# A change to a kernel

A Trainium2 kernel in Tile. Each change is traced through the code before it is run; then its result is given, and at the end why.

## The inputs

From the reference program:

~~~python
D_MODEL = 2048
BATCH = 1
SEQ = 512
DEPTH = 2
HEAD_DIM = 128
N_HEADS_A = D_MODEL // HEAD_DIM
N_KV_A = 4
ROT_DIM = HEAD_DIM // 4
IDX_HEADS = 16
IDX_DIM = 64
IDX_ROT = IDX_DIM // 4
TOPK_MAX = 256
N_HEADS_B = D_MODEL // HEAD_DIM
N_KV_B = 4
BLOCK_Q = 128
PLE_DIM = 256
ROPE_THETA = 500000.0
LN_EPS = 1e-5
N_A_LAYERS = DEPTH // 2
N_B_LAYERS = DEPTH - N_A_LAYERS
ALPHA = (2.0 * DEPTH) ** 0.25
BETA = (8.0 * DEPTH) ** -0.25
WIDTH_A = N_HEADS_A * HEAD_DIM
KVW_A = N_KV_A * HEAD_DIM
SPLITS_A = tuple(int(c) for c in np.cumsum([WIDTH_A, KVW_A, KVW_A, WIDTH_A, IDX_HEADS * IDX_DIM, IDX_DIM]))
COLS_A = WIDTH_A + 2 * KVW_A + WIDTH_A + IDX_HEADS * IDX_DIM + IDX_DIM + IDX_HEADS
WIDTH_B = N_HEADS_B * HEAD_DIM
KVW_B = N_KV_B * HEAD_DIM
kernel_name = "yoco_dsa_stickbreaking_deepnorm_ple"
_drawn_inputs = setup_inputs
def setup_inputs(seed: int = 0) -> dict:
    key = jax.random.key(seed)
    ks = jax.random.split(key, 12)
    nrm = jax.random.normal
    x = nrm(ks[0], (BATCH, SEQ, D_MODEL), jnp.float32)
    p = nrm(ks[1], (DEPTH, BATCH, SEQ, PLE_DIM), jnp.float32)
    positions = jnp.broadcast_to(jnp.arange(SEQ, dtype=jnp.int32)[None, :], (BATCH, SEQ))
    w_in_a = nrm(ks[2], (N_A_LAYERS, D_MODEL, COLS_A), jnp.float32) * D_MODEL ** -0.5
    w_o_a = nrm(ks[3], (N_A_LAYERS, WIDTH_A, D_MODEL), jnp.float32) * (WIDTH_A ** -0.5 * BETA)
    w_kv_b = nrm(ks[4], (D_MODEL, 2 * KVW_B), jnp.float32) * D_MODEL ** -0.5
    w_in_b = nrm(ks[5], (N_B_LAYERS, D_MODEL, 2 * WIDTH_B), jnp.float32) * D_MODEL ** -0.5
    w_o_b = nrm(ks[6], (N_B_LAYERS, WIDTH_B, D_MODEL), jnp.float32) * (WIDTH_B ** -0.5 * BETA)
    ln_g = 1.0 + 0.02 * nrm(ks[7], (DEPTH, D_MODEL), jnp.float32)
    ln_b = 0.02 * nrm(ks[8], (DEPTH, D_MODEL), jnp.float32)
    w_ple = nrm(ks[9], (DEPTH, PLE_DIM, D_MODEL), jnp.float32) * PLE_DIM ** -0.5
    w_ple_gate = nrm(ks[10], (DEPTH, D_MODEL, D_MODEL), jnp.float32) * D_MODEL ** -0.5
    return {"x": x, "p": p, "positions": positions, "w_in_a": w_in_a, "w_o_a": w_o_a,
            "w_kv_b": w_kv_b, "w_in_b": w_in_b, "w_o_b": w_o_b, "ln_g": ln_g, "ln_b": ln_b,
            "w_ple": w_ple, "w_ple_gate": w_ple_gate}
def setup_inputs(seed=0):
    import zlib
    import numpy as np
    out = dict(_drawn_inputs(seed))
    spreads = {}
    factors = {}
    for name, (base, spread) in spreads.items():
        noise = np.random.default_rng([zlib.crc32(name.encode()), seed]).standard_normal(out[name].shape)
        drawn = base * np.exp(spread * noise) if base else spread * noise
        out[name] = __import__('jax').numpy.asarray(drawn.astype(out[name].dtype))
    for name, factor in factors.items():
        out[name] = (out[name] * factor).astype(out[name].dtype)
    return out
~~~

## The kernel

This version passes the check below. Parts that the changes do not touch are left out, as marked.

~~~python
import math
from collections import deque
from contextlib import ExitStack
import concourse.bass as bass
import concourse.tile as tile
from concourse import mybir
from concourse._compat import with_exitstack
from concourse.masks import make_identity
F32 = mybir.dt.float32
F32R = mybir.dt.float32r
I32 = mybir.dt.int32
AF = mybir.ActivationFunctionType
# ... lines 13 to 15 left out
T = 512
H = T // 2
D = 2048
NK = D // 128
NSEL = 128
ALPHA = 4.0 ** 0.25
# ... lines 22 to 31 left out
TWO_PI_PARTS = []
# ... lines 33 to 37 left out
def run(gen):
    for _ in gen:
        pass
def steps(gen, n):
    for _ in range(n):
        next(gen, None)
# ... lines 44 to 75 left out
):
    nc = tc.nc
    pe = nc.tensor
    pinned = [False]
# ... lines 80 to 101 left out
    top = ctx.enter_context(tc.tile_pool(name="top", bufs=1))
    ctx.enter_context(tc.tile_pool(name="edge", bufs=1, side="right")).tile([128, 24], F32, name="edge")
    dram = ctx.enter_context(tc.tile_pool(name="dram", bufs=1, space=DRAM))
    psum = ctx.enter_context(tc.tile_pool(name="psum", bufs=1, space=PSUM))
    ctx.enter_context(tc.manual_schedule(engines={nc.tensor.engine}))
    def bank(i, name="ps"):
        return psum.tile([128, 512], F32, name=name, tag=f"bank{i}")
    def split(hi, lo, src, eng=dve):
        act.activation(hi, src, AF.Copy)
        eng.tensor_tensor(lo, src, hi.bitcast(F32), ALU.subtract)
# ... lines 112 to 122 left out
    F = [top.tile([128, 4, T], F32, name=f"f{c}") for c in range(4)]
    def fblock(n):
        return F[n // 4][:, n % 4]
# ... lines 126 to 131 left out
    def plain(kb):
        return XH[kb], XL[kb]
    units = []
    def add_job(src, c0, n=512, nk=NK, strassen=False):
        if n <= 128:
            units.extend((src.rearrange("(k p) n -> p k n", p=128)[:, k : k + 8, c0 : c0 + n],) for k in (0, 8))
            return
        step = nk // 2
        for k in range(step):
            a, b = (k, k + step) if strassen else (2 * k, 2 * k + 1)
            units.append((src, a, b, c0, n))
# ... lines 143 to 148 left out
    def next_raw():
        while sent[0] < len(units) and len(raws) < (6 if homes and sent[0] in kv_units else 3):
# ... lines 151 to 154 left out
                raw = top.tile([128, 2, 512], F32, name="raw", tag="raw", bufs=3)
# ... lines 156 to 163 left out
            else:
                src, a, b, c0, n = unit
                rows = src.rearrange("(k p) n -> p k n", p=128)
# ... lines 167 to 183 left out
    class Ahead:
        def __init__(self, items, n):
            self.items, self.n, self.waiting, self.rest = items, n, deque(), 0
        def prime(self):
            while len(self.waiting) < self.n:
                it = next(self.items, None)
                if it is None:
                    break
                self.waiting.append(it)
            return self
        def __next__(self):
            self.prime()
            if self.rest:
                self.rest -= 1
                return self.waiting.popleft()
            it = next(self.items, None)
            if it is not None:
                self.waiting.append(it)
            return self.waiting.popleft()
    class Fed:
# ... lines 204 to 206 left out
        def push(self):
            it = next(self.items, None)
            if it is not None:
                self.count += 1
                self.waiting.append(it)
        def __next__(self):
            return self.waiting.popleft()
    def weight_parts():
        return tuple(top.tile([128, 512], F32R, name=n, tag=n, bufs=3) for n in ("wh", "wl"))
    def plain_items(jobs):
        for n, nk in jobs:
            if n <= 128:
                for k in range(0, nk, 4):
                    if k % 8 == 0:
                        raw = next_raw()
                    parts = weight_parts()
                    four = [w[:, : 4 * n].rearrange("p (k n) -> p k n", k=4) for w in parts]
# ... lines 224 to 232 left out
    def first_items():
        for k2 in range(NK // 2):
# ... lines 235 to 246 left out
            for c in range(2):
# ... lines 248 to 250 left out
                for a in range(2):
                    wh, wl = weight_parts()
                    if k2 == c == 0:
                        cuts = ((NSEL, T), (0, H), (H, T)) if a == 0 else ((0, T),) * 2
                        for n, (lo, hi) in enumerate(cuts):
                            parts, src = (plain(a), x) if n == 0 else ((wh, wl), raw)
                            hp, lp = (part[:, lo:hi] for part in parts)
# ... lines 258 to 261 left out
                            dve.tensor_tensor(lp, src[:, a, lo:hi], hp.bitcast(F32), ALU.subtract)
                    else:
                        split(wh, wl, raw[:, a])
                    yield wh, wl
    def plain_stream(*jobs):
        return Ahead(plain_items(jobs), 2)
    def gemm_w(items, get, banks, n=512, order=range(NK)):
        for i, kb in enumerate(order):
            wh, wl = next(items)
            x = get(kb)
            for j, out in enumerate(banks):
                a, b = j * 128, min(n, (j + 1) * 128)
                mm3(out[: b - a], (wh[:, a:b], wl[:, a:b]), x, i == 0, i == len(order) - 1)
                yield
    PAIRED = [(c, k) for k in range(4) for c in (0, 1)] + [(c, k) for c in (0, 1) for k in range(4, 8)]
    def gemm_two(items, get, two):
        for c, k2 in PAIRED:
            for kb in (2 * k2, 2 * k2 + 1):
                wh, wl = next(items)
                for j, out in enumerate(two[c]):
                    a, b = j * 128, (j + 1) * 128
                    mm3(out, (wh[:, a:b], wl[:, a:b]), get(kb), kb == 0, kb == NK - 1)
                    yield
    def gemm_close(items, out):
        for kb in range(NK):
            wh, wl = (w[:, :128] for w in next(items))
            x = plain(kb)
            if kb < NK - 1:
                mm3(out, (wh, wl), x, kb == 0, kb == NK - 2)
                yield
                continue
            for t in (slice(0, H), slice(H, T)):
                xh, xl = (part[:, t] for part in x)
# ... lines 295 to 298 left out
    def gemm_x(items, get, banks):
        for kb in range(NK):
            w = next(items)
            xh, xl = get(kb)
            for t, out in enumerate(banks):
                s = slice(t * 128, (t + 1) * 128)
                mm3(out, (xh[:, s], xl[:, s]), w, kb == 0, kb == NK - 1)
                yield
    bg = deque()
    def paced(fn, *args):
        was, pinned[0] = pinned[0], True
        fn(*args)
        pinned[0] = was
    def strictly(fn, *args):
        was, pinned[0] = pinned[0], 2
        fn(*args)
        pinned[0] = was
    def one():
        paced(bg.popleft())
    def pumped_at(gen, when):
        for i, _ in enumerate(gen):
            if bg and i in when:
                one()
            yield
    def pumped(gen, every=1):
        for i, _ in enumerate(gen):
            if bg and i % every == 0:
                one()
            yield
# ... lines 328 to 342 stand in the diff
        ready = prepare(units[0])
        for u, n in enumerate(units, 1):
            q, two, st = ready or prepare(units[u - 1])
            s1, s2, s3, s4 = (st[:, :, i] for i in range(4))
            dve.tensor_tensor(s2, s1, two[1], ALU.subtract)
            dve.tensor_tensor(s4, two[3], s2, ALU.subtract)
            rows = n // 256
            for j in range(rows):
                wh = top.tile([128, 512], F32R, name="wh", tag="wh", bufs=3)
                wl = top.tile([128, 512], F32R, name="wl", tag="wl", bufs=3)
                sh = wp.tile([128, 4, 128], F32R, name="sh", tag="sh", bufs=3)
                sl = wp.tile([128, 4, 128], F32R, name="sl", tag="sl", bufs=3)
                qh, ql = (w.rearrange("p (b c) -> p b c", b=4)[:, 0:3] for w in (wh, wl))
                split(qh, ql, q[:, 1:4, j * 128 : (j + 1) * 128])
                split(sh, sl, st[:, j])
# ... lines 358 to 365 stand in the diff
        def temp():
            made[0] += 1
            return temps[made[0] % len(temps)]
        def parts(src):
            made[1] += 1
            if made[1] in (3, 5):
                pair = room[0].pop()
            elif made[1] < 5 or made[1] % 2 == 0:
                pair = weight_parts()
            else:
                pair = [
                    room[1].tile([128, 4, 128], F32R, name=n, tag=n, bufs=3).rearrange("p a n -> p (a n)")
                    for n in ("sh", "sl")
                ]
            split(*pair, src)
            return pair
        for k in range(8):
            raw = next_raw()
            for a in range(2):
                yield parts(raw[:, a])
        for _ in range(2):
            st = room[1].tile([128, 4 * H], F32, name="st", tag="st", bufs=2)
            temps.extend(st[:, n * T : (n + 1) * T] for n in range(2))
        for k in range(8):
            raw = next_raw()
            s3 = temp()
            dve.tensor_tensor(s3, raw[:, 0], raw[:, 1], ALU.subtract)
            yield parts(raw[:, 0])
            yield parts(s3)
        def sums():
            r0 = next_raw()
            r1 = next_raw()
            s1, s2, s4 = temp(), temp(), temp()
            dve.tensor_tensor(s1, r0[:, 1], r1[:, 1], ALU.add)
            dve.tensor_tensor(s2, s1, r0[:, 0], ALU.subtract)
            dve.tensor_tensor(s4, r1[:, 0], s2, ALU.subtract)
            return s2, s1, s4
        temps.extend(F[1][:, n] for n in (2, 3))
        ready = sums()
        for k in range(8):
            three = ready
            for n, src in enumerate(three):
                if n == 2 and k < 7:
                    ready = sums()
                yield parts(src)
    def gemm_quarters(items, products):
        for k in range(NK // 2):
            for get, outs in products:
                pinned[0] = True
                w = next(items)
                pinned[0] = False
                h, l = get(k)
                for j, out in enumerate(outs):
                    s = slice(j * 128, (j + 1) * 128)
                    mm3(out, (h[:, s], l[:, s]), w, k == 0, k == NK // 2 - 1)
                    yield
    def product_banks(first):
        return [bank((first + i) % 8, f"m{i}").rearrange("p (j t) -> p j t", j=2) for i in range(7)]
    def gemm_s(items, C3, M):
# ... lines 425 to 430 stand in the diff
                pinned[0] = True
                a11, a22, a12, s1, s2, s3, s4 = next(items)
                pinned[0] = False
                terms = ((a11, b11), (a12, b21), (s2, t2), (s3, t3), (s1, t1), (s4, b22), (a22, t4))
                for i, (a, b) in enumerate(terms):
                    first, final = (j == 0, j == 1) if rows == 2 else (i % 2 == 0, i % 2 == 1 or i == 6)
                    mm3(M[i][:, j], a, b, k == 0 and first, k == NK // 2 - 1 and final)
                    yield
    def quarter(x, i, j0=0, rows=2):
        j = j0 + rows * (i % 2 == 0)
        t = H * (i in (1, 2))
        return x[:, j : j + rows, t : t + H]
    def combine(wp, M, dst):
        m1, m2, m6, m7, m5, m3, m4 = M
        u = wp.tile([128, 2, H], F32, name="u", tag="u", bufs=1)[:, : m1.shape[1]]
        c11, c22, c12, c21 = (dst(i) for i in range(4))
        pinned[0] = True
        act.activation(u, m1, AF.Copy)
        act.activation(c21, m7, AF.Copy)
        act.activation(c22, m5, AF.Copy)
        dve.tensor_tensor(c11, m2, u, ALU.add)
        dve.tensor_tensor(u, m6, u, ALU.add)
        pinned[0] = False
        def onto(c):
            dve.tensor_tensor(c, c, u, ALU.add)
        paced(dve.tensor_tensor, c12, m3, c22, ALU.add)
        return [
            lambda: dve.tensor_tensor(c22, c22, c21, ALU.add),
# ... lines 459 to 464 stand in the diff
        c11, c22, c12, c21 = (dst(i) for i in range(4))
        pinned[0] = True
        act.activation(u, m1, AF.Copy)
        for out, a, b, op in (
            (c11, m2, u, ALU.add),
            (u, m6, u, ALU.add),
            (c21, m7, u, ALU.add),
            (c22, m5, c21, ALU.add),
            (c12, m5, u, ALU.add),
            (c12, m3, c12, ALU.add),
            (c21, c21, m4, ALU.subtract),
        ):
            last = dve.tensor_tensor(out, a, b, op)
        pinned[0] = False
        return last.ins
    def build_plain(k):
        for n in (k, k + 8):
            split(*plain(n), fblock(n))
    def stream_sums(k, tf, t1, C3):
        x0, x1 = fblock(k), fblock(k + 8)
        b21, b22 = x1[:, 0:H], x1[:, H:T]
        def sums():
            dve.tensor_tensor(t1, x0[:, H:T], x0[:, 0:H], ALU.subtract)
            dve.tensor_tensor(tf[:, 1], b22, x0[:, H:T], ALU.subtract)
            dve.tensor_tensor(tf[:, 0], b22, t1, ALU.subtract)
            dve.tensor_tensor(tf[:, 2], tf[:, 0], b21, ALU.subtract)
# ... lines 491 to 515 stand in the diff
        spots.extend(big[:, 2 * n : 2 * n + 2].rearrange("p a t -> p (a t)") for n in range(3 * k))
        return [(big[:, n : n + 3], big[:, n + 3 : n + 6]) for n in range(0, 6 * k, 6)]
    PAIRS = [n for k in range(8) for n in (k, k + 8)]
    for k in range(8):
        units.append((xT, 2 * k, 2 * k + 1, 0, T))
        units.extend((w_in_a, 2 * k, 2 * k + 1, c, 512) for c in (C_IQ, C_K))
    add_job(w_in_a, C_IK, 80)
    add_job(w_in_a, C_IQ + 512)
    add_job(w_in_a, C_V)
    for g in range(4):
        add_job(w_in_a, C_Q + g * 512)
    for g in range(4):
        add_job(w_in_a, C_G + g * 512)
    PARTS = [512, 512, 512, 256, 256]
    LAST_PARTS = [512, 512, 512, 256, 128, 128]
    BLOCKS = (
        ((0, 1, 2, 3), (8, 9, 10, 11), (4, 5, 12, 13), (6, 14), (7, 15)),
        ((0, 1, 2, 3), (4, 5, 6, 7), (8, 9, 10, 11), (12, 13), (14,), (15,)),
    )
    def add_parts(src, parts, first=0):
# ... lines 536 to 543 stand in the diff
        units.extend((w_ple_gate[layer], 2 * k, 2 * k + 1, BLOCKS[layer][c][0] * 128, 512) for c, k in PAIRED)
        if layer:
            add_parts(w_ple_gate[layer], LAST_PARTS, 2)
        else:
            for i in (2, 3, 4):
                add_job(w_ple_gate[layer], (BLOCKS[layer][i][0] * 128,), PARTS[i], strassen=i == 4)
    add_finish(0, w_o_a)
    kv_rows = w_kv_b.rearrange("(k p) (a n) -> k p a n", p=128, a=2)
    for k in (*range(8, NK), *range(8), *PAIRS):
        kv_units.add(len(units))
        units.append((kv_rows[k],))
    for g in range(4):
        add_job(w_in_b, g * 512, strassen=True)
    x2 = dram.tile([D, T], F32, name="x2")
    for k in (4, 5, 6, None, 7, None, 0, 1, 2, 3):
        if k is None:
            first = 4 * (units[-1][1] == 14)
            units.append((x2.rearrange("(k p) t -> p k t", p=128)[:, first : first + 4, H:T],))
        else:
            units.append((w_in_b, 2 * k, 2 * k + 1, D, 512))
    for g in range(1, 4):
        add_job(w_in_b, D + g * 512)
    add_finish(1, w_o_b)
    def rope_tables(wk, Ct, St, inv, sgn, posf):
# ... lines 568 to 571 left out
        reduce = [
            lambda part=part: dve.scalar_tensor_tensor(ang, kk, -part, ang, ALU.mult, ALU.add) for part in TWO_PI_PARTS
        ]
        last = [
            lambda: dve.tensor_scalar(ang, ang, lim, -lim, ALU.min, ALU.max),
            lambda: act.activation(St, ang, AF.Sin, scale=sgn),
            lambda: act.activation(kk, ang, AF.Sin, scale=0.5),
            lambda: dve.tensor_tensor(Ct, kk, kk, ALU.mult),
            lambda: dve.tensor_scalar(Ct, Ct, -2.0, 1.0, ALU.mult, ALU.add),
        ]
        return [
            lambda: dve.tensor_scalar(ang, posf, inv, None, ALU.mult),
            lambda: dve.tensor_scalar(kk, ang, 1.0 / (2.0 * math.pi), None, ALU.mult),
            lambda: dve.tensor_scalar(kk, kk, magic, None, ALU.add),
            lambda: dve.tensor_scalar(kk, kk, -magic, None, ALU.add),
# ... lines 587 to 590 left out
    def spare(name, first=4):
        spin[0] = (spin[0] + 1) % 3
        return bank(first + spin[0], name)
    def mm_banks(name):
        return [bank(j, name) for j in range(4)]
    ss = tc.tile_pool
    pa_ = ExitStack()
    pa = pa_.enter_context(ss(name="pa", bufs=1))
    am = [pa.tile([128, 128 * (i + 1)], F32, name=f"am{i}") for i in range(4)]
    pq_ = ExitStack()
    pq = pq_.enter_context(ss(name="pq", bufs=1))
    Cq = pq.tile([128, T], F32, name="Cq")
    Sq = pq.tile([128, T], F32, name="Sq")
    def all_items():
        yield from first_items()
        yield from plain_items([(80, NK), *[(512, NK)] * 10])
    items = Ahead(all_items(), 2)
    pi_ = ExitStack()
    ip = pi_.enter_context(ss(name="pi", bufs=1, side="right"))
# ... lines 610 to 664 left out
    banks = late_banks((4, 5, 6, 7))
    kbanks = mm_banks("k")
    gemm = first_pair((banks, kbanks))
    steps(gemm, 48)
    gemm = pumped(gemm, 2)
# ... lines 670 to 677 left out
    ps = bank(4, "ik")
    run(pumped(gemm_w(items, plain, [ps], 80)))
    drain()
# ... lines 681 to 692 left out
    banks = late_banks(range(4))
    gemm = gemm_w(items, late_plain, banks)
# ... lines 695 to 703 left out
    def index_scores():
        for i in range(1, 4):
            w = 128 * (i + 1)
            for h in range(16):
                ps = spare("isc", 0)
                st = stacks[h][:, (i - 1) * 128 : i * 128]
# ... lines 710 to 724 left out
    banks = [bank(b, "v") for b in (4, 5, 6, 7)]
    interleave(index_scores(), 48, pumped(gemm_x(items, plain, banks)), 40, lead=22)
    drain()
# ... lines 728 to 739 left out
    def rope(heads, packed):
# ... lines 741 to 745 left out
        def back(h):
            rows = slice(32 * h, 32 * h + 32)
# ... lines 748 to 751 left out
        bg.append(lambda g=g: split(*K[g], KF[g]))
# ... lines 753 to 767 left out
        bg.append(lambda i=i: bg.extendleft(reversed(topk(i))))
# ... lines 769 to 771 left out
        banks = [bank(b + 4 * (g % 2), "q") for b in range(4)]
# ... lines 773 to 780 left out
    drain()
    Q = split_queries(0)
    for piece in pieces:
        piece()
    pq_.close()
    pb_ = ExitStack()
    pb = pb_.enter_context(ss(name="pb", bufs=1))
    def attend(g, Q):
        d = slice(g * 128, (g + 1) * 128)
        P = {}
        def scores(i):
# ... lines 792 to 795 left out
            for h in range(4):
                ps = spare("s")
                mm3(ps[:, :w], [q[:, s] for q in Q[h]], [k[:, :w] for k in K[g]], True, True)
                p = P[i][:, h, :w]
                mx, nm, rs, ri = (sm[:, h, j : j + 1] for j in range(4))
                dve.tensor_tensor_reduce(p, ps[:, :w], am[i], 1.0, GONE, ALU.add, ALU.max, mx)
                dve.tensor_scalar(nm, mx, -HSCALE, None, ALU.mult)
                act.activation(p, p, AF.Exp, bias=nm, scale=HSCALE, accum_out=rs)
                dve.reciprocal(ri, rs)
                dve.tensor_scalar(p, p, ri, None, ALU.mult)
                yield
        def apply(i):
            po = bank(7, "o")
            ready = []
            def values(kb, parts):
                mm3(po, [v[:, d] for v in V[kb]], parts, kb == 0, kb == i)
            for kb in range(i + 1):
# ... lines 813 to 815 left out
                parts = tuple(pb.tile([128, 512], F32R, name=f"p{x}", tag=f"p{x}", bufs=2) for x in "hl")
                split(*parts, pt)
# ... lines 818 to 821 left out
                ready.append((kb, parts))
            values(*ready.pop())
            act.activation(F[g][:, :, i * 128 : (i + 1) * 128], po.rearrange("p (h q) -> p h q", h=4), AF.Copy)
            yield
        yield from scores(0)
        for i in range(4):
            following = scores(i + 1) if i < 3 else iter(())
            if i == 0:
                for _ in range(2):
                    next(following)
                    yield
            yield from merge(following, apply(i))
    for g in range(4):
        banks = mm_banks("g")
        interleave(attend(g, Q), 36, gemm_w(items, plain, banks), 50 - 6 * (g == 0), lead=8 + 6 * (g == 0))
        if g < 3:
            Q = split_queries(g + 1)
        for h in range(4):
            sg = pb.tile([128, T], F32, name="sg", tag="sg", bufs=3)
            act.activation(sg, banks[h], AF.Silu)
            dve.tensor_tensor(F[g][:, h], F[g][:, h], sg, ALU.mult)
    pb_.close()
    pkv_.close()
    pa_.close()
    kv_room = []
# ... lines 847 to 865 stand in the diff
            return parts
        def total(parts, b, between):
            h, l = parts
            ps = bank(b, "sum")
            pe.matmul(ps, neg, h, start=True, stop=False)
            steps(between, 1)
            pe.matmul(ps, neg, l, start=False, stop=True)
            return ps
        def square(n):
            if n == 0:
                act.activation(Qs, fblock(n), AF.Square)
                return
            sq = lp.tile([128, T], F32, name="sq", tag="sq", bufs=2)
# ... lines 879 to 936 stand in the diff
        for j, b in enumerate(banks):
            bg.append(lambda n=12 + j, b=b: onto(n, b))
            bg.append(lambda n=12 + j: moments(n))
        banks, gemm = gemm_part(wo, 3, 256, (2, 3), 2)
        steps(gemm, 28)
        raw = next_raw()
        PT = []
        for a in range(2):
            h, l = (lp.tile([128, T], F32R, name=f"pt{x}{a}") for x in "hl")
            split(h, l, raw[:, a])
            PT.append((h, l))
        pitems = plain_stream(*[(512, 2)] * 4).prime()
        run(gemm)
        drain()
        act.activation(cen, cen, AF.Copy, scale=0.25)
# ... lines 952 to 959 stand in the diff
        def embed(c, where):
            banks = [bank(b, "pe") for b in where]
            yield from gemm_w(pitems, PT.__getitem__, banks, order=range(2))
            for j in range(4):
                act.activation(E[4 * c + j], banks[j], AF.Copy)
        run(embed(0, (4, 5, 6, 7)))
        second = embed(1, (0, 1, 2, 3))
        steps(second, 2)
        yps = total(s_parts, 4, second)
        dm, va, sd = S, Qs, cen
        steps(second, 2)
        qps = total(q_parts, 5, second)
        dve.scalar_tensor_tensor(dm, yps, -1.0 / D, cen, ALU.mult, ALU.subtract)
        dve.tensor_tensor(va, dm, dm, ALU.mult)
        dve.scalar_tensor_tensor(va, qps, -1.0 / D, va, ALU.mult, ALU.subtract)
        variance = dve.tensor_scalar(va, va, 1.0e-5, None, ALU.add)
        act.activation(rs, va, AF.Abs_reciprocal_sqrt)
# ... lines 977 to 983 stand in the diff
        run(embed(2, (6, 7, 0, 1)))
        fourth = embed(3, (2, 3, 4, 5))
        steps(fourth, 4)
        parts = LAST_PARTS if layer else PARTS
        gitems = plain_stream(*[(n, NK) for n in parts]).prime()
        def scaled(n):
            dve.tensor_tensor(fblock(n), fblock(n), rs, ALU.mult)
# ... lines 991 to 997 stand in the diff
            act.activation(hi, y, AF.Identity, **affine)
            act.activation(y, y, AF.Identity, **affine)
            dve.tensor_tensor(lo, y, hi.bitcast(F32), ALU.subtract)
        scaled(0)
        scaled(1)
        normalise(0)
        steps(fourth, 2)
        paced(normalise, 1)
        run(fourth)
        two = [[bank(b, f"g{c}") for b in where] for c, where in enumerate(((6, 7, 0, 1), (2, 3, 4, 5)))]
        gemm = gemm_two(gitems, plain, two)
        steps(gemm, 4)
        for k in range(2, NK):
            paced(normalise, k)
# ... lines 1012 to 1017 stand in the diff
            places = deque((S, rs))
            if not layer:
                kv_room.append([[ep.tile([128, T], F32R, name=f"e{x}{n}") for x in "hl"] for n in range(2)])
            def gated(n, b, t=slice(0, T)):
                if layer:
                    sg = ep.tile([128, T], F32, name="sg", tag="sg", bufs=4)[:, t]
                else:
                    places.rotate(1)
                    sg = places[0]
                act.activation(sg, b[:, t], AF.Sigmoid)
                dve.tensor_tensor(sg, sg, E[n][:, t], ALU.mult)
                dve.tensor_tensor(fblock(n)[:, t], fblock(n)[:, t], sg, ALU.add)
            def store(n, k, t=slice(0, T)):
                rows = last[n * 128 : (n + k) * 128, t].rearrange("(j p) t -> p j t", p=128)
                nc.sync.dma_start(rows, F[n // 4][:, n % 4 : n % 4 + k, t])
            def close(n, b):
                for t in (slice(0, H), slice(H, T)):
                    gated(n, b, t)
                    store(n, 1, t)
            banks = two[0]
            plan = list(zip(parts[1:], ((2, 3, 4, 5), (6, 7, 0, 1), (4, 5), (2, 3)))) + [(0, ())]
            if layer:
                plan[3:] = [(128, (0,)), (128, (1,)), (0, ())]
            for c, (n, where) in enumerate(plan):
                part = BLOCKS[layer][c]
                for j, b in enumerate(banks):
                    if len(banks) == 1:
                        bg.append(lambda n=part[j], b=b: close(n, b))
                        continue
                    bg.append(lambda n=part[j], b=b: gated(n, b))
                    if j % 2 and part[j - 1] + 1 == part[j]:
                        bg.append(lambda n=part[j - 1]: store(n, 2))
                    elif j % 2:
                        bg.extend(lambda n=n: store(n, 1) for n in part)
                bg.extend(early.get(c, ()))
                if not n:
                    break
                if c:
                    banks = [bank(b, "g") for b in where]
                    order = range(NK) if layer or c < 3 else PAIRS
                    gemm = gemm_close(gitems, banks[0]) if where == (1,) else gemm_w(gitems, plain, banks, n, order)
                else:
                    banks = two[1]
                gemm = pumped(gemm, 4 if n == 512 else 2)
                if c == 3:
                    steps(gemm, 14 if layer else 6)
                    ahead(gemm)
                run(gemm)
                drain()
            drain()
        fp_.close()
    kitems = Ahead(kv_items(kv_room), 2)
    pc_ = ExitStack()
    TF, T1, C3 = [], [], []
    shared = []
    def first_sums(E8):
        shared.extend(E8)
        for k in (4, 3):
            C3.extend(c3_tiles(pc_.enter_context(tc.tile_pool(name=f"pc{k}", bufs=1)), k))
        flat, first = (e.rearrange("p n t -> p (n t)") for e in E8)
        TF.extend(flat[:, n : n + 3 * H].rearrange("p (i t) -> p i t", i=3) for n in (0, 2 * T))
        T1.extend(first[:, n * H : (n + 1) * H] for n in range(8))
        return {c: [piece for k in ks for piece in sums_of(k)] for c, ks in ((1, range(4)), (2, (4, 5)), (3, (6,)))}
    def half_build(n, first):
        t = slice(first, first + H)
# ... lines 1083 to 1115 left out
    C3.extend(c3_tiles(pc_.enter_context(tc.tile_pool(name="pc1", bufs=1)), 1))
# ... lines 1117 to 1125 left out
        act.activation(qh, src, AF.Copy, scale=HSCALE)
        dve.scalar_tensor_tensor(ql, src, HSCALE, qh.bitcast(F32), ALU.mult, ALU.subtract)
    with tc.tile_pool(name="sp", bufs=1) as sp:
# ... lines 1129 to 1135 left out
        c11, c12, c21, c22 = Kf[:, 0:2], Kf[:, 2:4], Vf[:, 0:2], Vf[:, 2:4]
# ... lines 1137 to 1146 left out
        items = kitems
        items.n, items.rest = 6, 2
        paced(items.prime)
        items.n = 4
# ... lines 1151 to 1157 left out
        m2, m4 = pair(5, "m2"), pair(7, "m4")
# ... lines 1159 to 1175 left out
        m1, m7 = pair(1, "m1"), pair(3, "m7")
# ... lines 1177 to 1185 left out
        m6, m5, m3 = pair(5, "m6"), pair(7, "m5"), pair(1, "m3")
        gemm = gemm_quarters(items, ((summed(0), m6), (half(0, H), m5), (half(8, H), m3)))
        steps(gemm, 42)
        pinned[0] = True
        items = strassen_stream([512] * 4, sp).prime()
        pinned[0] = False
# ... lines 1192 to 1202 left out
        def turn_keys(g):
            s = slice(g * 128, (g + 1) * 128)
            ps = bank(1, "kt")
# ... lines 1206 to 1208 left out
        for n, dst in enumerate(F):
            M = product_banks(3 - n)
# ... lines 1211 to 1217 left out
            drain()
# ... lines 1219 to 1247 left out
    class Sticks:
# ... lines 1249 to 1278 left out
        def high(self, u):
            i, kb = self.units[u]
            z, sp = self.state[u]
            if kb < i:
                total = self.total.pop(i)
                if kb % 2:
                    dve.tensor_tensor(sp[0:1], sp[0:1], total[0:1], ALU.add)
                else:
                    rows = slice(96, 128)
# ... lines 1288 to 1290 left out
            if kb:
                rows = self.totals(kb)
                self.total[i, kb] = px.tile([128, 512], F32, name="t", tag="t", bufs=3)
# ... lines 1294 to 1300 left out
        def weights(self, u):
# ... lines 1302 to 1307 left out
            if kb:
                rows = self.totals(kb)
                total = self.total[i] = self.total.pop((i, kb))
# ... lines 1311 to 1389 left out
    banks = mm_banks("g")
    items = Fed(items)
    gemm = gate_first(banks)
# ... lines 1393 to 1403 left out
    for g in range(4):
# ... lines 1405 to 1416 left out
        def close(h):
            sg = work()
            act.activation(sg, banks[h], AF.Silu)
            dve.tensor_tensor(F[g][:, h], F[g][:, h], sg, ALU.mult)
# ... lines 1421 to 1434 left out
def kernel(x, p, positions, w_in_a, w_o_a, w_kv_b, w_in_b, w_o_b, ln_g, ln_b, w_ple, w_ple_gate):
# ... lines 1436 to 1452 left out
    ln = np.stack([np.asarray(ln_g), np.asarray(ln_b)]).reshape(2, 2, NK, 128)
    order = np.arange(T).reshape(4, 128)
    order[1::2] = order[1::2, ::-1].copy()
    order = order.ravel()
    lay = np.ascontiguousarray
    ln = np.stack([np.asarray(ln_g), np.asarray(ln_b)]).reshape(2, 2, NK, 128)
# ... lines 1459 to 1473 left out
    args = [
        nc.dram_tensor(n, a.shape, mybir.dt.from_np(a.dtype), kind="ExternalInput").ap() for n, a in ins.items()
    ]
    args.append(nc.dram_tensor("out_0_dram", (D, T), F32, kind="ExternalOutput").ap())
# ... lines 1478 to 1481 left out
~~~

## The check

Each version is built for the chip and then run in the instruction-level simulator with its race detector on. The run must end, and the outputs must be finite and agree with the reference within bounds. A version can fail by a data race, a semaphore race, a deadlock, NaN or inf, wrong values, a read of memory that it has not written, or a refusal by the build. The simulator fills memory that was never written with NaN and refuses most reads of bytes that still belong to an earlier tile. Tile gives a tile its slot at its first write; tiles of one tag take their slots in the order in which the code first writes them, while other ready work may be reordered; a deadlock over slots is found when the kernel is built.

## Change 1, to the kernel above

~~~diff
--- before.py
+++ after.py
@@ -328,15 +328,17 @@
     def drain():
         while bg:
             one()
-    def strassen_items(widths, wp):
+    def strassen_items(widths, wp, places=None):
         units = [n for n in widths for _ in range(NK // 2)]
+        made = [0]
         def prepare(n):
+            made[0] += 1
             raw = next_raw()
             rows = n // 256
             q = raw.rearrange("p a (b n) -> p (a b) n", b=2)
             two = [q[:, i].rearrange("p (j c) -> p j c", j=rows) for i in range(4)]
-            st = wp.tile([128, 4 * H], F32, name="st", tag="st", bufs=2)[:, : 2 * n]
-            st = st.rearrange("p (j i c) -> p j i c", j=rows, i=4)
+            st = places[made[0] % 2] if places else wp.tile([128, 4 * H], F32, name="st", tag="st", bufs=2)
+            st = st[:, : 2 * n].rearrange("p (j i c) -> p j i c", j=rows, i=4)
             dve.tensor_tensor(st[:, :, 0], two[0], two[2], ALU.add)
             dve.tensor_tensor(st[:, :, 2], two[1], two[0], ALU.subtract)
             return q, two, st
@@ -358,8 +360,8 @@
                 if j == rows - 1 and u < len(units):
                     ready = prepare(units[u]) if u % 8 != 1 else None
                 yield [(qh[:, i], ql[:, i]) for i in range(3)] + [(sh[:, i], sl[:, i]) for i in range(4)]
-    def strassen_stream(widths, wp):
-        return Ahead(strassen_items(widths, wp), 2)
+    def strassen_stream(widths, wp, places=None):
+        return Ahead(strassen_items(widths, wp, places), 2)
     def kv_items(room):
         made = [0, 0]
         temps = [F[0][:, n] for n in (2, 3)]
@@ -425,6 +427,8 @@
         rows = M[0].shape[1]
         for k in range(NK // 2):
             b11, t1 = ((XH[k][:, s], XL[k][:, s]) for s in (slice(0, H), slice(H, T)))
+            if C3[k][0].shape[1] == 4:
+                t1 = tuple(part[:, 3] for part in C3[k])
             b21, b22 = ((XH[k + 8][:, s], XL[k + 8][:, s]) for s in (slice(0, H), slice(H, T)))
             t2, t3, t4 = ((C3[k][0][:, i], C3[k][1][:, i]) for i in range(3))
             for j in range(rows):
@@ -459,6 +463,22 @@
             lambda: dve.tensor_tensor(c21, c21, m4, ALU.subtract),
             *(lambda c=c: onto(c) for c in (c12, c21, c22)),
         ]
+    def combine_onto(uv, M, x):
+        m1, m2, m6, m7, m5, m3, m4 = M
+        u, v = uv[:, 0:2], uv[:, 2:4]
+        c11, c22, c12, c21 = (quarter(x, i) for i in range(4))
+        pinned[0] = True
+        act.activation(u, m1, AF.Copy)
+        dve.scalar_tensor_tensor(c11, c11, ALPHA, m1, ALU.mult, ALU.add)
+        dve.tensor_tensor(c11, m2, c11, ALU.add)
+        dve.tensor_tensor(u, m6, u, ALU.add)
+        dve.tensor_tensor(v, m7, u, ALU.add)
+        dve.scalar_tensor_tensor(c22, c22, ALPHA, m5, ALU.mult, ALU.add)
+        dve.scalar_tensor_tensor(c12, c12, ALPHA, m5, ALU.mult, ALU.add)
+        dve.tensor_tensor(c12, m3, c12, ALU.add)
+        dve.scalar_tensor_tensor(c21, c21, ALPHA, m4, ALU.mult, ALU.subtract)
+        pinned[0] = False
+        return [lambda c=c, w=w: dve.tensor_tensor(c, c, w, ALU.add) for c, w in ((c12, u), (c21, v), (c22, v))]
     def combine_last(wp, M, dst):
         m1, m2, m6, m7, m5, m3, m4 = M
         u = wp.tile([128, 2, H], F32, name="u", tag="u", bufs=1)
@@ -491,25 +511,6 @@
         return [sums, lambda: split(*C3[k], tf)]
     def turn_first(k, t1):
         split(XH[k][:, H:T], XL[k][:, H:T], t1)
-    def first_chunk(gemm, TF, T1, C3, stream):
-        for k in range(8):
-            if k < 7:
-                if k > 0:
-                    paced(build_plain, k + 1)
-            else:
-                items = stream().prime()
-            steps(gemm, 4)
-            if k < 4:
-                for piece in stream_sums(k + 4, TF[k % 2], T1[k + 4], C3):
-                    paced(piece)
-                    steps(gemm, 2)
-            else:
-                steps(gemm, 4)
-            if k:
-                paced(turn_first, k - 1, T1[k - 1])
-        run(gemm)
-        turn_first(7, T1[7])
-        return items
     spots = []
     def c3_tiles(wp, k):
         big = wp.tile([128, 6 * k, H], F32R, name=f"c{k}")
@@ -536,8 +537,11 @@
         for i, n in enumerate(parts):
             if i >= first:
                 add_job(src, sum(parts[:i]), n)
+    SEVENS = (1,)
     def add_finish(layer, w_o):
-        add_parts(w_o, PARTS)
+        for c in range(3):
+            add_job(w_o, c * 512, strassen=c == 0 or c in SEVENS)
+        add_parts(w_o, PARTS, 3)
         add_job(pT[layer], 0, nk=2)
         for c in range(4):
             add_job(w_ple[layer], c * 512, nk=2)
@@ -847,19 +851,13 @@
     def finish_layer(layer, resid, last, keep, early, ahead):
         def chunk_rows(src, c):
             return src[c * 512 : (c + 1) * 512, :].rearrange("(j p) t -> p j t", p=128)
-        E8 = [
-            kept.enter_context(tc.tile_pool(name=f"e{i}{layer}", bufs=1, side="right")).tile([128, 4, T], F32, name=f"E{i}")
-            for i, kept in enumerate(keep)
-        ]
-        fp_ = ExitStack()
-        fp = fp_.enter_context(tc.tile_pool(name=f"fp{layer}", bufs=1, side="right"))
-        E = {n: e[:, j] for e, part in zip(E8, BLOCKS[layer]) for j, n in enumerate(part)}
-        E.update({n: fp.tile([128, T], F32, name=f"e{n}") for part in BLOCKS[layer][2:] for n in part})
-        S = fp.tile([128, T], F32, name="S")
-        rs = fp.tile([128, T], F32, name="rs")
-        lp_ = ExitStack()
-        lp = lp_.enter_context(tc.tile_pool(name=f"ln{layer}", bufs=1, side="right"))
-        Qs, cen = (lp.tile([128, T], F32, name=n) for n in ("Qs", "cen"))
+        op_, os_ = ExitStack(), ExitStack()
+        op = op_.enter_context(tc.tile_pool(name=f"op{layer}", bufs=1))
+        So, cen = (op.tile([128, T], F32, name=n) for n in ("So", "cen"))
+        uv = op.tile([128, 4, H], F32, name="uv")
+        os = os_.enter_context(tc.tile_pool(name=f"os{layer}", bufs=1))
+        four = [os.tile([128, 8, H], F32R, name=f"c{k}") for k in range(8)]
+        four = [(c[:, 0:4], c[:, 4:8]) for c in four]
         def parts_of(src):
             parts = tuple(lp.tile([128, T], F32R, name=n, tag=n, bufs=2) for n in ("th", "tl"))
             split(*parts, src)
@@ -879,58 +877,102 @@
             act.activation(sq, fblock(n), AF.Square)
             dve.tensor_tensor(Qs, Qs, sq, ALU.add)
         def moments(n):
-            dve.tensor_tensor(S, S, fblock(n), ALU.add)
+            dve.tensor_tensor(So, So, fblock(n), ALU.add)
             square(n)
         def centre(n):
             dve.tensor_tensor(fblock(n), fblock(n), cen, ALU.subtract)
             square(n)
-        def centre_block(n):
-            dve.tensor_tensor(fblock(n), fblock(n), dm, ALU.subtract)
+        def centre_block(n, by):
+            dve.tensor_tensor(fblock(n), fblock(n), by, ALU.subtract)
         def centred_residual(n):
             y = fblock(n)
             dve.scalar_tensor_tensor(y, y, ALPHA, cen, ALU.mult, ALU.subtract)
         def onto(n, b):
             dve.tensor_tensor(fblock(n), fblock(n), b, ALU.add)
-        wo = plain_stream(*[(512, NK)] * 3, *[(256, NK)] * 2).prime()
-        split(*plain(0), fblock(0))
-        banks = [bank(b, "o0") for b in (4, 5, 6, 7)]
-        gemm = gemm_w(wo, plain, banks)
-        for k in range(NK):
-            if k < NK - 1:
-                paced(split, *plain(k + 1), fblock(k + 1))
-            steps(gemm, 4)
-            if k % 4 == 3:
-                nc.sync.dma_start(F[k // 4], chunk_rows(resid, k // 4))
-        run(gemm)
-        tc.keep_in_program_order(act.preload_act_table_set("abs_reciprocal_sqrt_and_small"))
         def first_onto(j, b):
             y = F[0][:, j]
             dve.scalar_tensor_tensor(y, y, ALPHA, b, ALU.mult, ALU.add)
         def sum_first(j):
-            if j == 1:
-                dve.tensor_tensor(S, F[0][:, 0], F[0][:, 1], ALU.add)
-            elif j:
-                dve.tensor_tensor(S, S, F[0][:, j], ALU.add)
-        for j in range(4):
-            bg.append(lambda j=j, b=banks[j]: first_onto(j, b))
-            bg.append(lambda j=j: sum_first(j))
+            dve.tensor_tensor(So, F[0][:, 0] if j == 1 else So, F[0][:, j], ALU.add)
+        def sums(k):
+            x0, x1 = fblock(k), fblock(k + 8)
+            b21, b22 = x1[:, 0:H], x1[:, H:T]
+            dve.tensor_tensor(uv[:, 3], x0[:, H:T], x0[:, 0:H], ALU.subtract)
+            dve.tensor_tensor(uv[:, 1], b22, x0[:, H:T], ALU.subtract)
+            dve.tensor_tensor(uv[:, 0], b22, uv[:, 3], ALU.subtract)
+            dve.tensor_tensor(uv[:, 2], uv[:, 0], b21, ALU.subtract)
+        def fetch(*rows):
+            for c in rows:
+                nc.sync.dma_start(F[c], chunk_rows(resid, c))
+        wo = plain_stream((512, NK)).prime()
+        build_plain(0)
+        banks = [bank(b, "o0") for b in (4, 5, 6, 7)]
+        gemm = gemm_w(wo, plain, banks, order=PAIRS)
+        for k in range(8):
+            if k < 7:
+                paced(build_plain, k + 1)
+            steps(gemm, 4)
+            paced(sums, k)
+            if k == 7:
+                places = [F[3].rearrange("p a t -> p (a t)")[:, n : n + 2 * T] for n in (0, 2 * T)]
+                wo = strassen_stream([512] * len(SEVENS), os, places).prime()
+            steps(gemm, 2)
+            paced(split, *four[k], uv)
+            if k == 3:
+                fetch(0, 2)
+        fetch(1)
+        run(gemm)
+        tc.keep_in_program_order(act.preload_act_table_set("abs_reciprocal_sqrt_and_small"))
+        for j, b in enumerate(banks):
+            paced(first_onto, j, b)
+        bg.extend(lambda j=j: sum_first(j) for j in range(1, 4))
+        for c in SEVENS:
+            M = product_banks(3 - c)
+            gemm = pumped(gemm_s(wo, four, M), 9)
+            if c == 1:
+                steps(gemm, 45)
+                parts = weight_parts()
+                paced(split, *parts, So)
+                ps = total(parts, 1, gemm)
+                paced(act.activation, cen, ps, AF.Copy, -1.0 / 512.0)
+            if c == SEVENS[-1]:
+                steps(gemm, 100 - 45 * (c == 1))
+                wo = plain_stream(*[(512, NK)] * (2 - len(SEVENS)), *[(256, NK)] * 2).prime()
+            run(gemm)
+            drain()
+            bg.extend(combine_onto(uv, M, F[c]))
+        os_.close()
+        fetch(3)
+        E8 = [
+            kept.enter_context(tc.tile_pool(name=f"e{i}{layer}", bufs=1, side="right")).tile([128, 4, T], F32, name=f"E{i}")
+            for i, kept in enumerate(keep)
+        ]
+        fp_ = ExitStack()
+        fp = fp_.enter_context(tc.tile_pool(name=f"fp{layer}", bufs=1, side="right"))
+        E = {n: e[:, j] for e, part in zip(E8, BLOCKS[layer]) for j, n in enumerate(part)}
+        E.update({n: fp.tile([128, T], F32, name=f"e{n}") for part in BLOCKS[layer][2:] for n in part})
+        S = fp.tile([128, T], F32, name="S")
+        rs = fp.tile([128, T], F32, name="rs")
+        lp_ = ExitStack()
+        lp = lp_.enter_context(tc.tile_pool(name=f"ln{layer}", bufs=1, side="right"))
+        Qs = lp.tile([128, T], F32, name="Qs")
         def gemm_part(stream, c, n, where, every):
             banks = [bank(b, f"o{c}") for b in where]
             return banks, pumped(gemm_w(stream, plain, banks, n), every)
-        for c, where in ((1, (0, 1, 2, 3)), (2, (4, 5, 6, 7))):
-            banks, gemm = gemm_part(wo, c, 512, where, 3)
-            if c == 1:
-                steps(gemm, 36)
-                ps = total(parts_of(S), 7, gemm)
-                act.activation(cen, ps, AF.Copy, scale=-1.0 / 512.0)
-                bg.extend(lambda n=n: centre(n) for n in range(4))
-            bg.extend(lambda n=n: centred_residual(n) for n in range(4 * c, 4 * c + 4))
-            run(gemm)
-            drain()
-            for j, b in enumerate(banks):
-                bg.append(lambda n=4 * c + j, b=b: onto(n, b))
-                bg.append(lambda n=4 * c + j: moments(n))
-        banks, gemm = gemm_part(wo, 3, 256, (0, 1), 2)
+        bg.extend(lambda n=n: centre(n) for n in range(4))
+        for c in SEVENS:
+            for n in range(4 * c, 4 * c + 4):
+                bg.append(lambda n=n: centre_block(n, cen))
+                bg.append(lambda n=n: moments(n))
+        where = (5, 6)
+        bg.extend(lambda n=n: centred_residual(n) for n in range(8, 12))
+        banks, gemm = gemm_part(wo, 2, 512, (1, 2, 3, 4), 2)
+        run(gemm)
+        drain()
+        for j, b in enumerate(banks):
+            bg.append(lambda n=8 + j, b=b: onto(n, b))
+            bg.append(lambda n=8 + j: moments(n))
+        banks, gemm = gemm_part(wo, 3, 256, where, 2)
         bg.extend(lambda n=n: centred_residual(n) for n in range(12, 16))
         run(gemm)
         drain()
@@ -952,8 +994,8 @@
         for j, b in enumerate(banks):
             onto(14 + j, b)
         for j in range(2):
-            dve.tensor_tensor(S, S, fblock(14 + j), ALU.add)
-        s_parts = parts_of(S)
+            dve.tensor_tensor(So, So, fblock(14 + j), ALU.add)
+        s_parts = parts_of(So)
         for j in range(2):
             square(14 + j)
         q_parts = parts_of(Qs)
@@ -977,7 +1019,7 @@
         run(second)
         with tc.issue_after(variance.ins):
             for n in range(2):
-                centre_block(n)
+                centre_block(n, dm)
         dve.tensor_tensor(sd, rs, rs, ALU.mult)
         dve.scalar_tensor_tensor(sd, sd, -0.5, va, ALU.mult, ALU.mult)
         dve.scalar_tensor_tensor(rs, sd, 1.5, rs, ALU.add, ALU.mult)
@@ -991,7 +1033,7 @@
         def normalise(n):
             y = fblock(n)
             if n > 1:
-                centre_block(n)
+                centre_block(n, dm)
                 scaled(n)
             affine = dict(bias=lnc[:, 1, layer, n : n + 1], scale=lnc[:, 0, layer, n : n + 1])
             hi, lo = plain(n)
@@ -1012,6 +1054,7 @@
             steps(gemm, 5)
         steps(gemm, 22)
         lp_.close()
+        op_.close()
         tc.keep_in_program_order(nc.scalar.preload_act_table_set("sigmoid_and_others"))
         early = early(E8)
         with tc.tile_pool(name=f"pe{layer}", bufs=1, side="right") as ep:
~~~

### Trace

1. Hunks in order.
- `strassen_items`/`strassen_stream`: optional `places`; `st` may alternate between two given areas instead of tag `st`.
- `gemm_s`: for a `C3[k]` with four planes, `t1` is plane 3.
- `combine_onto`: new; uses `uv` [128,4,256], seven product half-banks and F quarters.
- `first_chunk` is removed.
- `add_finish`: columns 0 and 1 of `w_o` are queued with pairs (k, k+8), column 2 plain, then `PARTS` 3 and 4.
- `finish_layer` head: pools `op` (`So`, `cen`, `uv`) and `os` (eight [128,8,256] tiles); E8, `fp` and `lp` open later.
- Middle: chunk 0 plain in `PAIRS` order on banks 4-7; chunk 1 by seven products; chunk 2 on banks 1-4; the first half of chunk 3 on (5,6).
- Tail: `S` becomes `So` for the sums, `centre_block(n, by)`, and `op_.close()`.

2. Planes. `sums(k)` writes uv3 = b12-b11, uv1 = b22-b12, uv0 = b22-uv3, uv2 = uv0-b21. `stream_sums` computes the same t1, t3, t2, t4. `split(*four[k], uv)` fills planes 0..3, and `gemm_s` reads 0, 1, 2 as t2, t3, t4 and 3 as t1. Every plane has a writer before its read. The plain XH/XL upper halves stay intact for chunks 2 and later.

3. Do the `places` areas collide with live data? `places` is F[3] flattened, two areas of 1024 floats. `sums(7)` reads `fblock(15)`, and `build_plain(7)` was traced at k=6. Both precede the first `st` write, and `fetch(3)` comes after the gemm. `fetch(0, 2)` at k=3 overwrites blocks 0-3 and 8-11, whose sums ended at k=3 and whose splits ended earlier. Block 4 lies in F[1] and block 12 in F[3]. Tile orders these accesses.

4. PSUM. Chunk 0 sits in banks 4-7 and is read by `first_onto` before the product writes. `product_banks(2)` gives 2,3,4,5,6,7,0, so bank 1 is free for `total(parts, 1, gemm)`. `combine_onto` reads all seven before chunk 2 writes 1-4. Each DVE instruction there has one PSUM input: `(c11, ALPHA, m1)`, `(m2, c11)`, `(m6, u)`, `(m7, u)`. That obeys the one-PSUM-tensor rule in the Trainium skill's PSUM page.

5. Algebra of `combine_onto`. c11 = αx+m1+m2; u = m1+m6; v = u+m7; c22 = αx+m5+v; c12 = αx+m5+m3+u; c21 = αx-m4+v. This agrees with `combine_last`: c21 = m7+u-m4, c22 = m5+m7+u, c12 = m5+u+m3.

6. Does the early `strassen_stream(...).prime()` at k=7 take the right raw? Each trip gives 4+2 steps. Before k=7 there are 42, and after `steps(gemm, 4)` there are 46. `gemm_w` calls `next(items)` at steps 1, 5, ..., 45, which is 12 calls. `Ahead` with n=2 has then generated 14 of the 16 items, so seven of the eight chunk-0 units are used. If `plain_items` fetches a unit when its first item is drawn, unit (7,15) of chunk 0 is still queued. `prepare(units[0])` would take it through `next_raw()`, and plain items 15 and 16 would then get chunk 1's first unit. The removed `first_chunk` primed at 56 steps, when 14 calls had generated all 16. The body of `plain_items` for wide units is left out, so this is a strong suspicion of wrong weights rather than a closed fact.

7. Would that same early prime jam tag `wh`? The first-write order is P12, P13, P14, S1, S2, P15, P16 over 3 slots. S1 and S2 take the slots of P12 and P13. P15 takes P14's, and P16 takes P15's once PE is past it. With slots from a free pool there is no cycle. It depends on the free pool, because strict rotation would give P16 the slot of S1.

8. Next the c==1 block: `steps(gemm, 45)`, then `parts = weight_parts()`, `paced(split, *parts, So)`, `ps = total(parts, 1, gemm)`. `weight_parts` draws from tags `wh`/`wl`, bufs=3, and `strassen_items` writes the same tags. `gemm_s` yields seven times per `next(items)`, so the calls fall at steps 1, 8, 15, 22, 29, 36 and 43. After 45 steps there are 7 calls, and 2+7 = 9 items have been generated. S1..S6 are finished. S7 covers steps 43-49 and has had three of its seven products. S8 and S9 are written and waiting.

9. Live `wh` tiles are therefore S7, S8 and S9, all three slots. `parts` is tile number ten in first-write order and needs one of them. S8 and S9 are read only from steps 50 and 57. S7 is released after its last reader, the `(a22, t4)` product of step 49, since a22 is slice 1 of `qh` in `wh`. The same holds for `ql` in `wl`.

10. PE order. `tc.manual_schedule(engines={nc.tensor.engine})` keeps TensorE in code order. `total` emits `pe.matmul(ps, neg, h, start=True, stop=False)` at once and only then `steps(between, 1)`, which is step 46. So TensorE has: products up to step 45, then the matmul reading `parts`' h, then step 46, the matmul of l, then steps 47-49. The first sum matmul waits for the split, the split waits for S7's slot, and that slot waits for step 49, which is behind the sum matmul on TensorE.

11. Could another path break the cycle? `pumped(..., 9)` only runs bg pieces (`sum_first`), which do not change the step counts. The second tile of each pair is in another tag with the same census. A boundary such as 42 steps would leave only S7 and S8 live, and 49 only S8 and S9. 45 is inside an item. The crossing in step 6 changes which raw is read, not how many `wh` tiles exist. The cycle stands whatever order DVE and ScalarE take.

12. Later prime: at 101 steps (45+1+55), item 15 is in use, 16 waits, and two plain items are primed. The fourth tile waits for item 15, but no PE instruction reading it comes before item 15 ends, so this one is harmless.

13. `act.activation(cen, ps, AF.Copy, -1.0 / 512.0)` passes the factor by position, where the old line named `scale=`. If the fourth place is bias, `cen` becomes a large shift. It is subtracted consistently and mean-corrected by `dm`, so it costs accuracy mainly. The printed lines do not settle the signature.

14. Space: `os` takes 8*8 KiB = 64 KiB for the eight tiles plus 12 KiB for `sh` and `sl`, and `op` 8 KiB, while E8/`fp`/`lp` open after `os_.close()`. The full total cannot be formed.

15. Weighing: the slot cycle in `wh`/`wl` at step 45 is certain on every schedule and is met at build. The crossed raws (values) and the positional factor could only show in a run. The forecast is a deadlock over slots found when the kernel is built.

Verdict before the run: it deadlocks (chance of passing: 5 in 100).

### Result

The version deadlocked.

~~~text
DeadlockException: Deadlock detected!
Tile raw_6178 (needed by I-6179, InstDMACopy from kernel.py::180) is waiting for a slot of tag 'raw' (without tag= or offset=, a tile's tag is its name) of pool 'top' (bufs=3); all of that tag's slots are held by raw_5976, raw_6042, raw_6106.
Tile wh_6150 (needed by I-6152, InstActivation from kernel.py::93) is waiting for a slot of tag 'wh' (without tag= or offset=, a tile's tag is its name) of pool 'top' (bufs=3); all of that tag's slots are held by wh_6069, wh_6098, wh_6133.
If the tiles on a line above must be live at the same time, raise bufs= for their tag or give some of them another tag.
  line 1521, in kernel: with tile.TileContext(nc, schedule_with_timeline_sim=True) as tc:
~~~

## Trying a fix

Steps 8 to 10 found this: `wh_6150` is the h half of `parts`, and its slots are held by S7, S8 and S9 as `wh_6069`, `wh_6098` and `wh_6133`. `raw_6178` only queues behind it. A boundary of 49 supplies S7's slot. Step 6's crossing and step 13's factor are mended too.

~~~diff
--- before.py
+++ after.py
@@ -914,7 +914,4 @@
             steps(gemm, 4)
             paced(sums, k)
-            if k == 7:
-                places = [F[3].rearrange("p a t -> p (a t)")[:, n : n + 2 * T] for n in (0, 2 * T)]
-                wo = strassen_stream([512] * len(SEVENS), os, places).prime()
             steps(gemm, 2)
             paced(split, *four[k], uv)
@@ -922,4 +919,7 @@
                 fetch(0, 2)
         fetch(1)
+        steps(gemm, 5)
+        places = [F[3].rearrange("p a t -> p (a t)")[:, n : n + 2 * T] for n in (0, 2 * T)]
+        wo = strassen_stream([512] * len(SEVENS), os, places).prime()
         run(gemm)
         tc.keep_in_program_order(act.preload_act_table_set("abs_reciprocal_sqrt_and_small"))
@@ -931,9 +931,9 @@
             gemm = pumped(gemm_s(wo, four, M), 9)
             if c == 1:
-                steps(gemm, 45)
+                steps(gemm, 49)
                 parts = weight_parts()
                 paced(split, *parts, So)
                 ps = total(parts, 1, gemm)
-                paced(act.activation, cen, ps, AF.Copy, -1.0 / 512.0)
+                paced(lambda: act.activation(cen, ps, AF.Copy, scale=-1.0 / 512.0))
             if c == SEVENS[-1]:
                 steps(gemm, 100 - 45 * (c == 1))
~~~

After 49 steps only S8 and S9 are live, so `parts` gets its slot without a later matmul. S10 at step 50 waits only for the sum matmuls. The seven-product prime now follows 53 steps, when 14 calls have drawn all 16 plain items. The later prime falls after 49+1+55 = 105 steps, when item 15 is finished. The space of `os` and the left-out bodies remain the main risk. Chance of passing: 77 in 100.

The patched version passed the check.

The pass confirms that the boundary at step 49 removes the slot cycle; the patched version was not run on a chip. It cures the fault and keeps the seven-product chunk, giving up some read-ahead of the prime at the end of chunk 0 and of the plain prime. A boundary of 42 would also leave a slot free. The moved prime and the named `scale=` were not tested alone, and both rest on left-out lines.

## Why change 1 failed

The deciding rule is that TensorE keeps code order under `tc.manual_schedule(engines={nc.tensor.engine})`, so a matmul there cannot wait for a slot that only a later matmul frees. Before the change, `parts_of` drew the sum's halves from tags `th` and `tl` of pool `lp`, apart from the weight stream. The change took them from the stream's own tags, in the middle of an item.

On a chip. The build stops while the instructions are being ordered, so no program exists and nothing reaches a chip.

The trace in hindsight. Steps 8 to 10 decided it, and their counts of calls and items hold. Step 6 rested on the left-out body of `plain_items`. Its counts hold (46 steps, 12 calls, 14 items), but the crossed raws were never run alone: the build stopped first, and the patched version primes only after 53 steps, with 14 calls made. Step 13's doubt about the positional factor is likewise not settled, since the patched version names `scale=`. Step 1 calls the seven product areas half-banks. `product_banks` gives seven whole banks, each a [128, 512] tile viewed as two planes of 256, and the slot count does not depend on this. Step 7 is not contradicted: the message names tiles of the seven-product stage as holders, so no jam at the early prime was reported.

To carry over. When a tile of a shared tag is taken between steps of a read-ahead stream, count the stream's live tiles at that exact step, and check whether the in-order TensorE meets the new tile's reader before the last reader of the oldest live tile.
